# A change to a kernel

A Trainium2 kernel in raw Bass. Each change is traced through the code before it is run; then its result is given, and at the end why.

## The inputs

From the reference program:

~~~python
D_MODEL = 1024
BATCH = 1
SEQ = 512
DEPTH = 2
N_EVEN = (DEPTH + 1) // 2
N_ODD = DEPTH // 2
D_FF = 2816
MIX_WIDTH = D_MODEL
HALF = MIX_WIDTH // 2
CONV_WIDTH = 4
RG_WIDTH = HALF
RG_BLOCKS = 8
RG_BLK = RG_WIDTH // RG_BLOCKS
RG_C = 8.0
ML_HEADS = 4
ML_DH = HALF // ML_HEADS
ML_CHUNK = 64
ML_NORM_EPS = 1e-6
RK_WIDTH = HALF
RK_HEADS = 8
RK_DH = RK_WIDTH // RK_HEADS
RK_DECAY_LORA = 32
RK_A_LORA = 32
RK_G_LORA = 64
RK_NORM_EPS = 64e-5
GLA_HEADS = 4
GLA_DK = 64
GLA_DV = HALF // GLA_HEADS
GLA_GATE_LORA = 16
GLA_TAU = 16.0
GLA_CHUNK = 64
GLA_NORM_EPS = 1e-5
DEEPNORM_ALPHA = (2.0 * DEPTH) ** 0.25
DEEPNORM_BETA = (8.0 * DEPTH) ** -0.25
LN_EPS = 1e-5
EVEN_SIZES = (RG_WIDTH, RG_WIDTH, 2 * HALF, HALF, HALF, 2 * ML_HEADS)
EVEN_IN = sum(EVEN_SIZES)
RK_SIZES = (RK_WIDTH, RK_WIDTH, RK_WIDTH, RK_DECAY_LORA, RK_A_LORA, RK_G_LORA)
RK_IN = sum(RK_SIZES)
GLA_SIZES = (GLA_HEADS * GLA_DK, GLA_HEADS * GLA_DK, HALF, GLA_GATE_LORA, HALF)
GRID_W = 64
NA_KH = 8
def setup_inputs(seed=0):
    out = dict(first_inputs(seed))
    for name, value in second_inputs(seed + 1).items():
        if name != "x":
            out[name + "_2"] = value
    return out
def setup_inputs(seed=0):
    import zlib
    import numpy as np
    out = dict(_drawn_inputs(seed))
    spreads = {}
    factors = {'mem_norm_g_2': 2.716}
    for name, (base, spread) in spreads.items():
        noise = np.random.default_rng([zlib.crc32(name.encode()), seed]).standard_normal(out[name].shape)
        drawn = base * np.exp(spread * noise) if base else spread * noise
        out[name] = __import__('jax').numpy.asarray(drawn.astype(out[name].dtype))
    for name, factor in factors.items():
        out[name] = (out[name] * factor).astype(out[name].dtype)
    return out
~~~

## The kernel

This version passes the check below. Parts that the changes do not touch are left out, as marked.

~~~python
from contextlib import ExitStack, nullcontext
import numpy as np
import concourse.bass as bass
from concourse import mybir
from dataclasses import dataclass
F32 = mybir.dt.float32
F32R = mybir.dt.float32r
ALU = mybir.AluOpType
ACT = mybir.ActivationFunctionType
AX_X = mybir.AxisListType.X
P = 128
S = 512
D = 1024
KT = D // P
DEPTH = 2
DFF = 2816
FT = DFF // P
FH = FT // 2
CHUNK = 2 * KT * P
LOG_EXP = "natural_log_exp_and_others"
ALPHA = (2.0 * DEPTH) ** 0.25
LN_EPS = 1e-5
PRIME = 4
def stream_plan():
    plan = []
# ... lines 26 to 34 left out
class Signal:
    def __init__(self, sem, base=PRIME):
        self.sem, self.base = sem, base
    def at(self, n):
        return self.base + n
# ... lines 40 to 43 left out
    return w.reshape(KT, P, n, P).transpose(2, 1, 0, 3)
def tiles_out(w):
# ... lines 46 to 52 stand in the diff
    n = tiles.shape[0] // 2
    return tiles.reshape(n, 2, P, KT, P).transpose(0, 2, 1, 3, 4).reshape(n, P, CHUNK)
# ... lines 55 to 59 left out
def lay_out_weights(i):
    plan = stream_plan()
    out = np.zeros((len(plan), P, CHUNK), np.float32)
    at = 0
# ... lines 64 to 114 left out
    at, out = 0, {}
# ... lines 116 to 124 left out
        at = start[name]
# ... lines 126 to 135 left out
class Boundary:
    layer: int
    which: int
    scale: float
    banks: tuple
    used: tuple
    acc: object
# ... lines 143 to 148 stand in the diff
    def add(self, ins):
        self.n += 1
        ins.then_inc(self.sig.sem, 1)
        return self.n
    def wait(self, n=None):
        self.eng.wait_ge(self.sig.sem, self.sig.at(self.n if n is None else n))
# ... lines 155 to 174 left out
def program(nc, t):
    plan = stream_plan()
# ... lines 177 to 179 left out
    with ctx:
        def sb(name, shape, dt=F32, scope=ctx):
            return scope.enter_context(nc.sbuf_tensor(name, shape, dt))
# ... lines 183 to 187 left out
        raw = sb("raw", [P, 2, CHUNK])
        w_hi = sb("w_hi", [P, 2, CHUNK], F32R)
        w_lo = sb("w_lo", [P, 2, CHUNK], F32R)
        X = sb("X", [P, KT, S])
# ... lines 192 to 199 left out
        bank = [ctx.enter_context(nc.psum_tensor(f"bank{b}", [P, S], F32)) for b in range(8)]
# ... lines 201 to 203 left out
        raw_loaded = [ctx.enter_context(nc.semaphore(f"raw_loaded{s}")) for s in range(2)]
# ... lines 205 to 209 left out
        hi_ready, lo_ready, chunk_used = signal("hi_ready"), signal("lo_ready"), signal("chunk_used")
        psum_ready = signal("psum_ready")
        part_ready, part_free = signal("part_ready"), signal("part_free")
# ... lines 213 to 216 left out
        zsum_ready, mean_ready, centred = signal("zsum_ready"), signal("mean_ready"), signal("centred")
        lead_scaled, lead_shifted, var_ready = signal("lead_scaled"), signal("lead_shifted"), signal("var_ready")
        square_ready, square_used, scale_ready = signal("square_ready"), signal("square_used"), signal("scale_ready")
        scaled, x_ready, split_ready = signal("scaled"), signal("x_ready"), signal("split_ready")
        act_ready, product_ready, rounded = signal("act_ready"), signal("product_ready"), signal("rounded")
        rest_ready, z_ready = signal("rest_ready"), signal("z_ready")
# ... lines 223 to 240 left out
        def end_stage(**counts):
            for name, n in counts.items():
                signals[name].advance(n)
            stage_no[0] += 1
# ... lines 245 to 250 left out
        def split_hi(act, n0, i, u, size):
# ... lines 252 to 255 left out
        def split_lo(dve, n0, i, u, size):
            c, s = i * 2 + (n0 + u), (n0 + u) % 2
            dve.wait_ge(hi_ready.sem, c + (PRIME + 1))
            dve.tensor_tensor(w_lo[:, s, 0:size], raw[:, s, 0:size], w_hi[:, s, 0:size].bitcast(F32),
                              ALU.subtract).then_inc(lo_ready.sem, 1)
        def for_chunks(eng, n, body, unroll=2, peel=2):
# ... lines 262 to 270 left out
        def ahead(step, eng, n0, n, k):
            def body(i, u):
                if isinstance(i, int):
                    c = n0 + 2 * i + u + k
                    if c < n_chunks:
                        step(eng, c - c % 2, 0, c % 2, plan[c][1])
# ... lines 277 to 288 stand in the diff
            for _ in range(n):
                pe.matmul(bank[b][:, :], const["identity"], X[:, 0, :], start=True, stop=True)
        def x_parts():
            return (lambda k: x_hi[:, k, :]), (lambda k: x_lo[:, k, :])
        with nc.Block() as block:
            @block.sync
            def _(sp):
                for sig in signals.values():
                    sp.sem_inc(sig.sem, PRIME)
# ... lines 298 to 316 left out
        def stage_block(joined=False):
            if not joined:
                blocks.close()
                open_block[0] = blocks.enter_context(nc.Block())
            return nullcontext(open_block[0])
# ... lines 322 to 329 stand in the diff
                x = X[:, k, halves[t]]
                dve.tensor_tensor(x, x, bank[7 - t][:, 0:HS], ALU.subtract).then_inc(lead_shifted.sem, 1)
            def scale(t, k):
                x = X[:, k, halves[t]]
                dve.wait_ge(lead_shifted.sem, lead_shifted.at(t * KT + k + 1))
                dve.scalar_tensor_tensor(out=x, in0=x, scalar=col("ln_g", (nb.layer * 3 + nb.which) * KT + k),
                                         in1=stats[:, 0, halves[t]], op0=ALU.mult, op1=ALU.mult).then_inc(lead_scaled.sem, 1)
            for t in range(2):
                half_variance(dve, nb, t)
                centre(t, 0)
                for k in range(KT):
                    if k + 1 < KT:
                        centre(t, k + 1)
                    if k == 0:
                        dve.wait_ge(half_rstd[nb.p].sem, half_rstd[nb.p].at(2 * t + 2))
# ... lines 345 to 360 stand in the diff
                    bias = col("ln_b", (nb.layer * 3 + nb.which) * KT + k)
                    act.wait_ge(lead_scaled.sem, lead_scaled.at(q + 1))
                    act.activation(x_hi[:, k, halves[t]], x, ACT.Identity, bias=bias).then_inc(x_ready.sem, 1)
                    act.activation(x, x, ACT.Identity, bias=bias).then_inc(rounded.sem, 1)
# ... lines 365 to 378 stand in the diff
            act.activation(X[:, k, :], X[:, k, :], ACT.Identity, bias=col("ln_b", n), scale=col("ln_g", n))\
                .then_inc(x_ready.sem, 1)
            act.wait_ge(x_ready.sem, x_ready.at(k + 1))
# ... lines 382 to 388 stand in the diff
                pool.tensor_tensor(x_lo[:, k, t], X[:, k, t], x_hi[:, k, t].bitcast(F32),
                                   ALU.subtract).then_inc(split_ready.sem, 1)
        def lead_tensor(pe, n0):
            nb = norm[0]
            pe.wait_ge(lo_ready.sem, PRIME + n0 + 1)
            for t in range(2):
                xt, yt = (lambda k: x_hi[:, k, halves[t]]), (lambda k: x_lo[:, k, halves[t]])
# ... lines 396 to 412 stand in the diff
                act.wait_ge(x_loaded[k], 16)
                act.activation(x_hi[:, k, :], X[:, k, :], ACT.Copy).then_inc(rounded.sem, 1)
        def whole_lead_pool(pool):
            for k in range(KT):
                pool.wait_ge(rounded.sem, rounded.at(k + 1))
                pool.tensor_tensor(x_lo[:, k, :], X[:, k, :], x_hi[:, k, :].bitcast(F32),
                                   ALU.subtract).then_inc(split_ready.sem, 1)
        def whole_lead_tensor(pe, n0):
            pe.wait_ge(lo_ready.sem, PRIME + n0 + 1)
# ... lines 422 to 426 left out
            mm.then_inc(chunk_used.sem, 1)
        def lead_counts():
# ... lines 429 to 431 left out
            counts = dict(lead_scaled=n, lead_shifted=n, x_ready=n, rounded=n, split_ready=n)
            counts.update({f"{name}{norm[0].p}": c for name, c in LATE.items()})
            counts[f"half_psum{norm[0].p}"] += norm[0].used[0] is None
# ... lines 435 to 444 stand in the diff
            pe.matmul(bank[7][:, :], const["mean_d"], acc, start=True, stop=False)
            pe.wait_ge(square_used.sem, square_used.at(KT - 2))
            pe.matmul(bank[vb][:, :], const["mean_d"], accq, start=True, stop=False)
            pe.wait_ge(centred.sem, centred.at(KT))
            pe.matmul(bank[7][:, :], const["mean_d"], X[:, KT - 1, :], start=False, stop=True)
# ... lines 450 to 465 stand in the diff
            dve.tensor_tensor(stats[:, 0, :], bank[vb][:, :], stats[:, 1, :], ALU.subtract).then_inc(var_ready.sem, 1)
            dve.wait_ge(scale_ready.sem, scale_ready.at(2))
            dve.tensor_tensor(stats[:, 1, :], bank[7][:, :], stats[:, 0, :], ALU.mult)
        def square_scalar(act, k, accq, sq):
            act.wait_ge(centred.sem, centred.at(k + 1))
            if k > 2:
                act.wait_ge(square_used.sem, square_used.at(k - 2))
            act.activation(sq[:, k % 2, :] if k else accq, X[:, k, :], ACT.Square).then_inc(square_ready.sem, 1)
# ... lines 474 to 482 left out
        def half_sums(pe, nb, t):
            b = bank[7 - t]
            if t == 0:
                pe.wait_ge(part_ready.sem, part_ready.at(KT - 3))
                pe.wait_ge(square_used.sem, square_used.at(KT - 3))
            else:
                pe.wait_ge(half_centred[nb.p].sem, half_centred[nb.p].at(4))
            pe.wait_ge(half_part[nb.p].sem, half_part[nb.p].at(2 * t + 2))
            pe.matmul(b[:, 0:HS], const["mean_d"], nb.acc[:, halves[t]], start=True, stop=False, skip_group_check=True)
            pe.matmul(b[:, HS:S], const["mean_d"], nb.accq[:, halves[t]], start=False, stop=False, skip_group_check=True)
        def half_stats(pe, nb, t):
            b = bank[7 - t]
            pe.wait_ge(half_centred[nb.p].sem, half_centred[nb.p].at(2 * t + 2))
            pe.matmul(b[:, 0:HS], const["mean_d"], X[:, KT - 1, halves[t]], start=False, stop=True, skip_group_check=True)
            pe.wait_ge(half_squared[nb.p].sem, half_squared[nb.p].at(2 * t + 2))
            pe.matmul(b[:, HS:S], const["mean_d"], nb.sq[:, 1, halves[t]], start=False, stop=True,
                      skip_group_check=True).then_inc(half_means[nb.p].sem, 1)
        def half_tiles(pe, nb, tiles, hi, lo, first, c=None):
            part = lambda f, t: (lambda k: f(k)[:, halves[t]])
            for v, (s, at, ks) in enumerate(tiles):
                if c is not None:
# ... lines 504 to 524 stand in the diff
            if t == 0:
                dve.wait_ge(half_shifted[nb.p].sem, half_shifted[nb.p].at(v + 1))
                dve.wait_ge(half_psum[nb.p].sem, half_psum[nb.p].at(v + 1))
            elif nb.used[v] is None:
                dve.wait_ge(half_psum[nb.p].sem, half_psum[nb.p].at(3))
            else:
                dve.wait_ge(chunk_used.sem, PRIME + nb.used[v] + 1)
            dve.scalar_tensor_tensor(out=x, in0=bank[nb.banks[v]][:, halves[t]], scalar=nb.scale, in1=x,
                                     op0=ALU.mult, op1=ALU.add).then_inc(half_centred[nb.p].sem, 1)
# ... lines 534 to 544 left out
        def half_part_sum(pool, nb, t):
# ... lines 546 to 549 left out
            acc, accq = nb.acc[:, halves[t]], nb.accq[:, halves[t]]
            pool.tensor_tensor(acc, acc, X[:, KT - 2, halves[t]], ALU.add).then_inc(half_part[nb.p].sem, 1)
            pool.wait_ge(half_squared[nb.p].sem, half_squared[nb.p].at(2 * t + 1))
            pool.tensor_tensor(accq, accq, nb.sq[:, 0, halves[t]], ALU.add).then_inc(half_part[nb.p].sem, 1)
        def half_square(act, nb, t):
            act.wait_ge(half_means[nb.p].sem, half_means[nb.p].at(t + 1))
            act.activation(stats[:, 1, halves[t]], bank[7 - t][:, 0:HS], ACT.Square).then_inc(half_var[nb.p].sem, 1)
        def half_scale(act, nb, t):
            rstd, var, done = stats[:, 0, halves[t]], half_var[nb.p], half_rstd[nb.p]
            act.wait_ge(var.sem, var.at(2 * t + 2))
# ... lines 560 to 567 stand in the diff
            for k in range(1, n):
                pool.wait_ge(centred.sem, centred.at(k + 1))
                pool.wait_ge(part_ready.sem, part_ready.at(k - 1))
                pool.tensor_tensor(acc, acc if k > 1 else X[:, 0, :], X[:, k, :], ALU.add).then_inc(part_ready.sem, 1)
                pool.wait_ge(square_ready.sem, square_ready.at(k + 1))
                pool.wait_ge(square_used.sem, square_used.at(k - 1))
# ... lines 574 to 581 stand in the diff
            n0 = c_next[0]
            n1 = n0 + FT
            c_next[0] = n1 + 2 * KT
            scope = ExitStack()
            with scope:
                nm = f"f{stage_no[0]}_"
                g_hi = sb(nm + "g_hi", [P, FT, S], F32R, scope)
                g_lo = sb(nm + "g_lo", [P, FT, S], F32R, scope)
                silu = sb(nm + "silu", [P, 2, S], F32, scope)
                prod = sb(nm + "prod", [P, 2, S], F32, scope)
                acc, accq, sq, VB = prod[:, 0, :], prod[:, 1, :], silu, 3
                hi, lo = x_parts()
                late = not (l == DEPTH - 1 and which == 2)
# ... lines 595 to 601 stand in the diff
                        for_chunks(sp, FT, ahead(fetch, sp, n0, FT, 2))
                        for_chunks(sp, 2 * KT, ahead(fetch, sp, n1, 2 * KT, 2))
                    @block.tensor
                    def _(pe):
                        def gate_up(i, u):
                            s, j = (n0 + u) % 2, i * 2 + u
                            pe.wait_ge(lo_ready.sem, j + (PRIME + n0 + 1))
# ... lines 609 to 640 left out
                        if not late:
                            for v in range(2):
                                down(BEFORE // 2, v)
                            tail_tensor(pe, acc, accq, sq, VB)
                            return
                        g, h = (lambda k: g_hi[:, k, :]), (lambda k: g_lo[:, k, :])
# ... lines 647 to 655 stand in the diff
                        def rest(i, u):
                            j = i * 2 + u
                            act.wait_ge(chunk_used.sem, j + (PRIME + n0 + 1))
# ... lines 659 to 661 left out
                            act.activation(g_hi[:, j, :], prod[:, u, :], ACT.Copy).then_inc(rounded.sem, 1)
                        def body(i, u):
                            split(i, u)
# ... lines 665 to 671 stand in the diff
                            whole_lead_scalar(act)
                            split(0, 0)
# ... lines 674 to 682 left out
                        for j in range(2 * BEFORE, 2 * KT - late):
                            split2(j // 2, j % 2)
                            if j == 2 * BEFORE:
                                for k in range(BEFORE):
                                    square_scalar(act, k, accq, sq)
                        if not late:
                            for k in range(BEFORE, KT):
                                square_scalar(act, k, accq, sq)
# ... lines 691 to 696 stand in the diff
                    def _(dve):
                        split = ahead(split_lo, dve, n0, FT, 1)
# ... lines 699 to 704 left out
                        def body(i, u):
                            split(i, u)
# ... lines 707 to 713 stand in the diff
                            body(0, 0)
                            body(0, 1)
# ... lines 716 to 721 left out
                        for n in range(BEFORE if late else KT):
                            split2(n, 0)
                            split2(n, 1)
                            dve.wait_ge(chunk_used.sem, PRIME + n1 + 2 * n + 2)
# ... lines 726 to 728 left out
                            return
                        split2(BEFORE, 0)
# ... lines 731 to 738 stand in the diff
                            j = i * 2 + u
                            pool.wait_ge(rounded.sem, rounded.at(lead_tiles + 1) + j)
                            pool.tensor_tensor(g_lo[:, j, :], prod[:, u, :], g_hi[:, j, :].bitcast(F32),
                                               ALU.subtract).then_inc(rest_ready.sem, 1)
# ... lines 743 to 754 left out
        def mixer_out(l):
# ... lines 756 to 758 left out
            scope = ExitStack()
            with scope:
# ... lines 761 to 769 stand in the diff
                        for_chunks(sp, n, ahead(fetch, sp, n0, n, 2), peel=n)
                    @block.tensor
                    def _(pe):
                        for j in range(n):
                            u = j % 2
                            s = (n0 + u) % 2
                            pe.wait_ge(lo_ready.sem, PRIME + n0 + j + 1)
                            pe.wait_ge(z_ready.sem, z_ready.at(2 * j - 2))
                            if j == n - 1:
                                half_tiles(pe, nb, [(s, v * KT * P, range(KT)) for v in range(2)], hi, lo, True)
                                return
# ... lines 781 to 796 stand in the diff
                    def _(dve):
                        split = ahead(split_lo, dve, n0, n, 1)
                        for j in range(n - 1):
                            split(j // 2, j % 2)
                            for v in range(2):
                                if v == 0:
# ... lines 803 to 817 stand in the diff
            c_next[0] = n0 + EVEN_TILES // 2
            with ExitStack() as scope:
                arena = sb("even_arena", [P, 93 * 256], F32, scope)
                rate = sb("rg_rate", [P, 8], F32, scope)
                ucol = sb("ml_ucol", [P, S // P * 4], F32, scope)
                def at(kb, *shape, rows=P):
                    n = int(np.prod(shape))
                    ap = arena[0:rows, kb * 256:kb * 256 + n]
                    return ap.rearrange("p (a b) -> p a b", b=shape[-1])
# ... lines 827 to 834 left out
        def even_project(n0, at, U, QK, O, VT, fr, rate, ucol):
# ... lines 836 to 842 left out
            hi, lo = x_parts()
            GATES, RGG, VV, QKK, OO = 2, 3, 5, 7, 11
            with stage_block(True) as block:
# ... lines 846 to 889 left out
                def _(act):
                    ch = Chain(act, act_chain)
                    split = ahead(split_hi, act, n0, n, 1)
                    def leave(j, out, k, f):
                        act.wait_ge(chunk_used.sem, PRIME + n0 + j + 1)
# ... lines 895 to 897 left out
                    def sigmoids(k):
                        act.wait_ge(psum_ready.sem, psum_ready.at(k + 1))
                        b = 4 + 2 * (k % 2)
                        act.activation(R[:, k, :], bank[b][:, :], ACT.Sigmoid, bias=col("rg_ba", k))
                        act.activation(I[:, k, :], bank[b + 1][:, :], ACT.Sigmoid, bias=col("rg_bx", k)).then_inc(gates_ready.sem, 1)
                    def silu(k):
# ... lines 904 to 910 stand in the diff
                        if j == 0:
# ... lines 912 to 917 left out
                        elif j == GATES:
                            act.wait_ge(chunk_used.sem, PRIME + n0 + j + 1)
# ... lines 920 to 972 left out
                def _(dve):
                    ch = Chain(dve, dve_chain)
                    split = ahead(split_lo, dve, n0, n, 1)
# ... lines 976 to 992 left out
                    def rg_scan(k):
# ... lines 994 to 998 left out
                        dve.wait_ge(bank_free[0].sem, bank_free[0].at(3))
# ... lines 1000 to 1006 stand in the diff
                        if j < GATES:
# ... lines 1008 to 1059 left out
        def mlstm(at, U, QK, O, VT, fr, ucol):
            H4, ST = 4, S // P
            scale = float(P) ** -0.5
# ... lines 1063 to 1065 left out
            sq, rs = at(32, 2, S), at(36, 2, S)
# ... lines 1067 to 1228 left out
            end_stage(psum_ready=H4, score_ready=H4, weight_arg=H4, weight_ready=H4, inflow_ready=ST * H4, floor_ready=H4,
                      masked=ST * H4, attended=H4, gates_ready=H4, decay_ready=2 * H4, h_ready=H4, mean_ready=H4, centred=H4,
                      square_ready=H4, square_used=H4, scale_ready=2 * H4, y_ready=H4, rounded=H4, x_ready=4, rest_ready=H4,
                      dve_chain=2 * H4)
        def odd_mixer(l):
            n0 = c_next[0]
            c_next[0] = n0 + ODD_TILES // 2
            with ExitStack() as scope:
                arena = sb("odd_arena", [P, 99 * 256], F32, scope)
                def at(kb, *shape, rows=P):
                    n = int(np.prod(shape))
                    ap = arena[0:rows, int(kb * 256):int(kb * 256) + n]
                    return ap if len(shape) == 1 else ap.rearrange("p (a b) -> p a b", b=shape[1])
                RK = at(0, 13, S)
# ... lines 1243 to 1249 left out
        def gla(n0, at, RK, one_less, OG, GO, lora, scan_reset):
            n = ODD_TILES // 2
            C, NB, H4 = 64, S // P, 4
            NC = S // C
# ... lines 1254 to 1266 left out
            hi, lo = x_parts()
            dest = [(GQ, 0), (GQ, 1), (GK, 0), (GK, 1)] + [(GV, k) for k in range(4)] + [(GD, None)]
            dest += [(GO, k) for k in range(4)] + [(RK, 12)] + [(RK, k) for k in range(12)]
            with stage_block(True) as block:
                @block.sync
                def _(sp):
                    sp.wait_ge(lead_shifted.sem, lead_shifted.at(KT + 1))
                    sp.dma_start(gB[:, :], t["gla_gB"]).then_inc(loads_done, 16)
# ... lines 1275 to 1281 stand in the diff
                def _(pe):
                    def chunk(i, u):
                        s = (n0 + u) % 2
                        pe.wait_ge(lo_ready.sem, i * 2 + (PRIME + n0 + u + 1))
                        pe.wait_ge(bank_free[u].sem, bank_free[u].at(0) + i)
                        linear(pe, bank[2 * u][:, :], s, 0, range(KT), hi, lo)
                        linear(pe, bank[2 * u + 1][:, :], s, KT * P, range(KT), hi, lo).then_inc(chunk_used.sem, 1)
# ... lines 1289 to 1374 left out
                def _(act):
                    ch = Chain(act, act_chain)
                    split = ahead(split_hi, act, n0, n, 1)
# ... lines 1378 to 1389 left out
                    def copy_v(b):
                        act.wait_ge(vt_psum.sem, vt_psum.at(b + 1))
                        act.activation(VT[:, b, :], bank[(6, 7, 4, 5)[b]][:, :], ACT.Copy).then_inc(vt_ready.sem, 1)
                    def copy_head(h):
# ... lines 1394 to 1400 stand in the diff
                        if j <= 6:
                            leave(j)
                        if j == 5:
                            act.wait_ge(psum_ready.sem, psum_ready.at(1))
# ... lines 1405 to 1435 left out
                def _(dve):
                    ch = Chain(dve, dve_chain)
                    split = ahead(split_lo, dve, n0, n, 1)
# ... lines 1439 to 1445 stand in the diff
                    def shift(j):
                        dve.wait_ge(chunk_used.sem, PRIME + n0 + j + 1)
                        for v in range(2):
# ... lines 1449 to 1454 left out
                            last = dve.scalar_tensor_tensor(
# ... lines 1456 to 1524 left out
        def rwkv(at, RK, one_less, OG, GO, lora, reset):
            C, NB, H8 = 32, S // P, 8
            NC = S // C
# ... lines 1528 to 1532 left out
            last = at(54, 4, NC)
# ... lines 1534 to 1539 left out
        def rwkv_features(at, RK, one_less, KD, BI, BV, last, masks, kappa, lora, reset):
            C = 32
            A, CUM, SQ, CE = at(72, 4, S), at(80, 4, S), at(88, 2, S), at(92, 2, S)
# ... lines 1543 to 1546 left out
            with stage_block() as block:
# ... lines 1548 to 1613 left out
                def _(dve):
                    ch = Chain(dve, dve_chain)
                    def early(k):
                        r, key, sq = RK[:, k, :], RK[:, 4 + k, :], SQ[:, k % 2, :]
# ... lines 1618 to 1671 left out
        def rwkv_solve(at, KD, BI, TT, low, OG, GO):
# ... lines 1673 to 1677 left out
            sq, rs = at(88, 2, S), at(92, 2, S)
# ... lines 1679 to 1767 left out
            end_stage(masked=2 * NB, score_ready=2 * NB, dve_chain=3 + 2 * (C - 1), mean_ready=H4, centred=H4,
                      square_ready=H4, square_used=H4, scale_ready=2 * H4, y_ready=H4, h_ready=H4, rounded=H4, rest_ready=H4)
        def rwkv_chunks(at, RK, KD, BI, TT, last, strict, incl):
# ... lines 1771 to 1783 left out
            with stage_block() as block:
                @block.tensor
                def _(pe):
# ... lines 1787 to 1803 left out
                    def before(b):
# ... lines 1805 to 1852 left out
                    def output(b):
# ... lines 1854 to 1856 left out
                        for h in TURNS:
                            pe.matmul(o(h, slice(0, P)), VT[:, cells(h)], A2[:, h, :], start=h % 4 == 0, stop=False,
                                      skip_group_check=True)
# ... lines 1860 to 2083 left out
        def finish_scalar(act, work, n, b, after=0):
# ... lines 2085 to 2088 left out
        def finish_pool(pool, work, after=0):
# ... lines 2090 to 2094 left out
        def finish_tensor(pe, work, after=0):
# ... lines 2096 to 2236 left out
        def attend(l, Q, KM, VM, o_hi, o_lo, work, factor):
            NP, NG = KT // 2, 12
# ... lines 2239 to 2267 left out
            with ExitStack() as scope:
                VB = sb(f"t{l}_vb", [P, 3, 4, P], F32, scope)
# ... lines 2270 to 2860 left out
        at = 64 * (b % 2)
# ... lines 2862 to 2865 left out
    tile, first = np.arange(4), np.array([0, 8, 24, 32])
# ... lines 2867 to 2872 left out
        at = np.broadcast_to(kr - r + 7, seen.shape), np.where(seen, key - col + 15, 0)
# ... lines 2874 to 2912 left out
~~~

## The check

Each version is built for the chip and then run in the instruction-level simulator with its race detector on. The run must end, and the outputs must be finite and agree with the reference within bounds. A version can fail by a data race, a semaphore race, a deadlock, NaN or inf, wrong values, a read of memory that it has not written, or a refusal by the build. The simulator fills memory that was never written with NaN and refuses most reads of bytes that still belong to an earlier tile.

## Change 1, to the kernel above

~~~diff
--- before.py
+++ after.py
@@ -46,7 +46,7 @@
     return w.reshape(2, FH, P, KT, P).transpose(3, 0, 2, 1, 4).reshape(2 * KT, P, FH * P)
 def last_tiles_together(pieces):
     n = len(pieces)
-    return pieces[[*range(n - 4), n - 4, n - 2, n - 3, n - 1]]
+    return pieces[[*range(n - 4), n - 3, n - 1, n - 4, n - 2]]
 def pad_cols(w, n):
     return np.pad(w, ((0, 0), (0, n - w.shape[1])))
 def pairs(tiles):
@@ -143,6 +143,9 @@
     accq: object
     sq: object
     p: int
+    early: tuple = ()
+    gone: int = 0
+    one_early: bool = False
 class Chain:
     def __init__(self, eng, sig):
         self.eng, self.sig, self.n = eng, sig, 0
@@ -277,12 +280,15 @@
                 else:
                     step(eng, n0 + k, i, u, plan[n0][1])
             return body
+        def wide(g, k):
+            return g[:, k:k + 4, :].rearrange("p a b -> p (a b)")
         def linear(pe, out, s, at, kts, hi, lo, first=True, last=True, group=True):
+            wh, wl = (w_hi[:, s, :], w_lo[:, s, :]) if isinstance(s, int) else s
             for n, k in enumerate(kts):
                 w = slice(at + n * P, at + n * P + P)
-                pe.matmul(out, w_hi[:, s, w], hi(k), start=first and n == 0, stop=False, skip_group_check=not group)
-                pe.matmul(out, w_hi[:, s, w], lo(k), start=False, stop=False, skip_group_check=not group)
-                mm = pe.matmul(out, w_lo[:, s, w], hi(k), start=False, stop=last and n == len(kts) - 1,
+                pe.matmul(out, wh[:, w], hi(k), start=first and n == 0, stop=False, skip_group_check=not group)
+                pe.matmul(out, wh[:, w], lo(k), start=False, stop=False, skip_group_check=not group)
+                mm = pe.matmul(out, wl[:, w], hi(k), start=False, stop=last and n == len(kts) - 1,
                                skip_group_check=not group)
             return mm
         def warm(pe, b, n):
@@ -322,8 +328,20 @@
         norm = [None]
         HS = S // 2
         halves = (slice(0, HS), slice(HS, S))
-        def one_chunk(step, eng, c):
-            step(eng, c - c % 2, 0, c % 2, plan[c][1])
+        def early_hi(act, nb, c, v):
+            act.wait_ge(raw_loaded[c % 2], (c // 2 + 1) * 16)
+            act.wait_ge(chunk_used.sem, PRIME + nb.gone)
+            act.activation(nb.early[v][0], raw[:, c % 2, :], ACT.Copy).then_inc(hi_ready.sem, 1)
+        def early_lo(dve, nb, c, v):
+            dve.wait_ge(hi_ready.sem, PRIME + c + 1)
+            dve.tensor_tensor(nb.early[v][1], raw[:, c % 2, :], nb.early[v][0].bitcast(F32),
+                              ALU.subtract).then_inc(lo_ready.sem, 1)
+        def third_hi(act, c):
+            act.wait_ge(raw_loaded[c % 2], (c // 2 + 1) * 16)
+            act.wait_ge(chunk_used.sem, PRIME + c - 3)
+            act.activation(w_hi[:, c % 2, :], raw[:, c % 2, :], ACT.Copy).then_inc(hi_ready.sem, 1)
+        def third_lo(dve, c):
+            split_lo(dve, c - c % 2, 0, c % 2, CHUNK)
         def lead_vector(dve, n0):
             nb = norm[0]
             def centre(t, k):
@@ -345,16 +363,17 @@
                     scale(t, k)
                     if t == 0 and k == 0:
                         half_residual(dve, nb, 1, 0)
-                    elif t == 0 and k == 1:
-                        one_chunk(split_lo, dve, n0)
+                    elif t == 0 and k == 2 and nb.one_early:
+                        early_lo(dve, nb, n0 + 1, 1)
+                    elif t == 0 and k == 4:
                         half_residual(dve, nb, 1, 1)
-                if t == 0:
-                    one_chunk(split_lo, dve, n0 + 1)
+            third_lo(dve, n0 + 2)
         def lead_scalar(act, n0):
             nb = norm[0]
             half_square(act, nb, 0)
             half_scale(act, nb, 0)
-            one_chunk(split_hi, act, n0)
+            if nb.one_early:
+                early_hi(act, nb, n0 + 1, 1)
             for t in range(2):
                 for k in range(KT):
                     x, q = X[:, k, halves[t]], t * KT + k
@@ -365,14 +384,13 @@
                     if t == 0:
                         if k == 0:
                             square_half(act, nb, 1, 0)
-                        elif k == 2:
+                        elif k == 4:
                             square_half(act, nb, 1, 1)
-                        elif k == 4:
+                        elif k == 6:
                             half_square(act, nb, 1)
-                        elif k == 5:
-                            one_chunk(split_hi, act, n0 + 1)
                         elif k == 7:
                             half_scale(act, nb, 1)
+            third_hi(act, n0 + 2)
         def lead_gain(act, k):
             n = (norm[0].layer * 3 + norm[0].which) * KT + k
             act.wait_ge(lead_shifted.sem, lead_shifted.at(k + 1))
@@ -382,7 +400,7 @@
         def lead_pool(pool):
             nb = norm[0]
             for q in range(2 * KT):
-                if q == 1:
+                if q == 2:
                     half_part_sum(pool, nb, 1)
                 k, t = q % KT, halves[q // KT]
                 pool.wait_ge(rounded.sem, rounded.at(q + 1))
@@ -396,17 +414,17 @@
                 for k in range(KT):
                     pe.wait_ge(split_ready.sem, split_ready.at(t * KT + k + 1))
                     for v in range(2):
-                        mm = linear(pe, bank[v][:, halves[t]], n0 % 2, (v * KT + k) * P, [k], xt, yt, first=k == 0,
+                        mm = linear(pe, bank[v][:, halves[t]], nb.early[0], (v * KT + k) * P, [k], xt, yt, first=k == 0,
                                     last=k == KT - 1, group=False)
-                    if t == 0 and k == 2:
-                        half_sums(pe, nb, 1)
-                        half_stats(pe, nb, 1)
+                if t == 0:
+                    half_sums(pe, nb, 1)
+                    half_stats(pe, nb, 1)
                 if t == 1:
                     mm.then_inc(chunk_used.sem, 1)
                 else:
                     pe.wait_ge(lo_ready.sem, PRIME + n0 + 2)
                 for v in range(2):
-                    mm = linear(pe, bank[2 + v][:, halves[t]], (n0 + 1) % 2, v * KT * P, range(KT), xt, yt, group=False)
+                    mm = linear(pe, bank[2 + v][:, halves[t]], nb.early[1], v * KT * P, range(KT), xt, yt, group=False)
             mm.then_inc(chunk_used.sem, 1)
         def whole_lead_scalar(act):
             for k in range(KT):
@@ -435,10 +453,10 @@
             return counts
         SHIFT = 4
         BEFORE = 6
-        def shift_tensor(pe, acc):
+        def shift_tensor(pe, acc, shift=SHIFT):
             if norm[0] is None:
                 pe.wait_ge(loads_done, 48)
-            pe.wait_ge(zsum_ready.sem, zsum_ready.at(SHIFT - 1))
+            pe.wait_ge(zsum_ready.sem, zsum_ready.at(shift - 1))
             pe.matmul(bank[6][:, :], const["mean_d"], acc, start=True, stop=True).then_inc(mean_ready.sem, 1)
         def tail_tensor(pe, acc, accq, sq, vb):
             pe.wait_ge(part_ready.sem, part_ready.at(KT - 2))
@@ -450,16 +468,16 @@
             pe.wait_ge(square_ready.sem, square_ready.at(KT))
             pe.matmul(bank[vb][:, :], const["mean_d"], sq[:, (KT - 1) % 2, :], start=False, stop=True)\
                 .then_inc(mean_ready.sem, 1)
-        def centre_vector(dve, n, scale, b):
+        def centre_vector(dve, n, scale, b, before=BEFORE, shift=SHIFT):
             dve.scalar_tensor_tensor(out=X[:, n, :], in0=b[:, :], scalar=scale, in1=X[:, n, :],
                                      op0=ALU.mult, op1=ALU.add).then_inc(z_ready.sem, 1)
-            if n < BEFORE - 1:
+            if n < before - 1:
                 return
-            if n == BEFORE - 1:
+            if n == before - 1:
                 dve.wait_ge(mean_ready.sem, mean_ready.at(1))
-            for k in range(BEFORE) if n == BEFORE - 1 else [n]:
+            for k in range(before) if n == before - 1 else [n]:
                 dve.wait_ge(z_ready.sem, z_ready.at(k + 1))
-                dve.scalar_tensor_tensor(out=X[:, k, :], in0=bank[6][:, :], scalar=-float(KT / SHIFT), in1=X[:, k, :],
+                dve.scalar_tensor_tensor(out=X[:, k, :], in0=bank[6][:, :], scalar=-float(KT / shift), in1=X[:, k, :],
                                          op0=ALU.mult, op1=ALU.add).then_inc(centred.sem, 1)
         def tail_vector(dve, vb):
             dve.wait_ge(var_ready.sem, var_ready.at(1))
@@ -504,21 +522,21 @@
                     pe.wait_ge(lo_ready.sem, PRIME + c + v + 1)
                 linear(pe, bank[nb.banks[v]][:, 0:HS], s, at, ks, part(hi, 0), part(lo, 0), first=first, last=True,
                        group=False).then_inc(half_psum[nb.p].sem, 1)
+            half_sums(pe, nb, 0)
             for v, (s, at, ks) in enumerate(tiles):
                 pe.wait_ge(half_centred[nb.p].sem, half_centred[nb.p].at(v + 1))
-                out, n = bank[nb.banks[v]][:, HS:S], len(ks) // 2 + 2
+                out, n = bank[nb.banks[v]][:, HS:S], 3
                 mm = linear(pe, out, s, at, ks[:n], part(hi, 1), part(lo, 1), first=first, last=False, group=False)
                 if v == 0:
-                    half_sums(pe, nb, 0)
                     half_stats(pe, nb, 0)
                 mm = linear(pe, out, s, at + n * P, ks[n:], part(hi, 1), part(lo, 1), first=False, last=True, group=False)
                 if nb.used[v] is None:
                     mm.then_inc(half_psum[nb.p].sem, 1)
                 else:
                     mm.then_inc(chunk_used.sem, 1)
-        def half_shift(dve, nb):
+        def half_shift(dve, nb, shift=SHIFT):
             for k in (KT - 2, KT - 1):
-                dve.scalar_tensor_tensor(out=X[:, k, :], in0=bank[6][:, :], scalar=-float(KT / SHIFT), in1=X[:, k, :],
+                dve.scalar_tensor_tensor(out=X[:, k, :], in0=bank[6][:, :], scalar=-float(KT / shift), in1=X[:, k, :],
                                          op0=ALU.mult, op1=ALU.add).then_inc(half_shifted[nb.p].sem, 1)
         def half_residual(dve, nb, t, v):
             x = X[:, KT - 2 + v, halves[t]]
@@ -560,8 +578,8 @@
             act.activation(rstd, rstd, ACT.Ln, bias=col("eps_deepnorm")).then_inc(done.sem, 1)
             act.wait_ge(done.sem, done.at(2 * t + 1))
             act.activation(rstd, rstd, ACT.Exp, scale=-0.5).then_inc(done.sem, 1)
-        def sums_pool(pool, acc, accq, sq, n=KT - 1):
-            for k in range(1, SHIFT):
+        def sums_pool(pool, acc, accq, sq, n=KT - 1, shift=SHIFT):
+            for k in range(1, shift):
                 pool.wait_ge(z_ready.sem, z_ready.at(k + 1))
                 pool.wait_ge(zsum_ready.sem, zsum_ready.at(k - 1))
                 pool.tensor_tensor(acc, acc if k > 1 else X[:, 0, :], X[:, k, :], ALU.add).then_inc(zsum_ready.sem, 1)
@@ -574,8 +592,8 @@
                 pool.tensor_tensor(accq, accq, sq[:, k % 2, :], ALU.add).then_inc(square_used.sem, 1)
         NORM = dict(zsum_ready=SHIFT - 1, mean_ready=2, centred=KT, square_ready=KT, square_used=KT - 2, part_ready=KT - 2,
                     var_ready=2, scale_ready=2, z_ready=KT)
-        EARLY = dict(zsum_ready=SHIFT - 1, mean_ready=1, centred=BEFORE, square_ready=BEFORE, square_used=KT - 3,
-                     part_ready=KT - 3, z_ready=BEFORE)
+        EARLY = dict(zsum_ready=SHIFT - 1, mean_ready=1, centred=KT - 2, square_ready=KT - 2, square_used=KT - 3,
+                     part_ready=KT - 3, z_ready=KT - 2)
         LATE = dict(half_psum=2, half_shifted=2, half_centred=4, half_squared=4, half_part=4, half_means=2, half_var=4,
                     half_rstd=4)
         def swiglu(l, which):
@@ -595,7 +613,8 @@
                 joined = norm[0] is not None
                 lead_tiles = 2 * KT if joined else KT
                 c6 = n1 + 2 * KT - 4
-                nb = Boundary(l, which, 0.5 / ALPHA, (4, 5), (c6 + 2, c6 + 3), acc, accq, sq, 1 - norm[0].p if joined else 0)
+                nb = Boundary(l, which, 0.5 / ALPHA, (4, 5), (c6 + 2, c6 + 3), acc, accq, sq, 1 - norm[0].p if joined else 0,
+                              tuple((wide(g_hi, k), wide(g_lo, k)) for k in (FH, FH + 4)), c6 + 2, True)
                 with stage_block(joined) as block:
                     @block.sync
                     def _(sp):
@@ -647,9 +666,9 @@
                         for v in range(2):
                             pe.wait_ge(lo_ready.sem, PRIME + c6 + v + 1)
                             pe.wait_ge(z_ready.sem, z_ready.at(BEFORE - 1 + v))
-                            linear(pe, bank[4 + v][:, :], (c6 + v) % 2, 0, range(0, FH), g, h, last=False, group=False)\
+                            linear(pe, bank[4 + v][:, :], (c6 + v) % 2, 0, range(FH, FT), g, h, last=False, group=False)\
                                 .then_inc(chunk_used.sem, 1)
-                        half_tiles(pe, nb, [((c6 + v) % 2, 0, range(FH, FT)) for v in range(2)], g, h, False, c6 + 2)
+                        half_tiles(pe, nb, [((c6 + v) % 2, 0, range(0, FH)) for v in range(2)], g, h, False, c6 + 2)
                     @block.scalar
                     def _(act):
                         split = ahead(split_hi, act, n0, FT, 1)
@@ -665,7 +684,6 @@
                             rest(i, u)
                         if joined:
                             lead_scalar(act, n0)
-                            split(0, 1)
                             rest(0, 0)
                             rest(0, 1)
                         else:
@@ -691,6 +709,7 @@
                             tail_scalar(act)
                             return
                         act.preload_act_table_set(LOG_EXP)
+                        early_hi(act, nb, n1 + 2 * KT, 0)
                         for v in range(2):
                             square_half(act, nb, 0, v)
                     @block.vector
@@ -707,7 +726,6 @@
                             rest(i, u)
                         if joined:
                             lead_vector(dve, n0)
-                            split(0, 1)
                             rest(0, 0)
                             rest(0, 1)
                         else:
@@ -731,8 +749,9 @@
                         half_shift(dve, nb)
                         split2(BEFORE, 1)
                         split2(BEFORE + 1, 0)
-                        for v in range(2):
-                            half_residual(dve, nb, 0, v)
+                        half_residual(dve, nb, 0, 0)
+                        early_lo(dve, nb, n1 + 2 * KT, 0)
+                        half_residual(dve, nb, 0, 1)
                     @block.gpsimd
                     def _(pool):
                         def body(i, u):
@@ -761,9 +780,14 @@
                 nm = f"o{stage_no[0]}_"
                 sq = sb(nm + "sq", [P, 2, S], F32, scope)
                 sums = sb(nm + "sums", [P, 2, S], F32, scope)
+                sb(nm + "below", [P, 14 * 256], F32, scope)
+                early_his = sb(nm + "early_hi", [P, 2, CHUNK], F32R, scope)
+                sb(nm + "between", [P, 28 * 256], F32, scope)
+                early_los = sb(nm + "early_lo", [P, 2, CHUNK], F32R, scope)
+                early = tuple((early_his[:, v, :], early_los[:, v, :]) for v in range(2))
                 acc, accq = sums[:, 0, :], sums[:, 1, :]
                 hi, lo = x_parts()
-                nb = Boundary(l, 1, 1.0 / ALPHA, (2, 3), (None, n0 + n - 1), acc, accq, sq, 1 - norm[0].p)
+                nb = Boundary(l, 1, 1.0 / ALPHA, (2, 3), (None, n0 + n - 1), acc, accq, sq, 1 - norm[0].p, early, n0)
                 with stage_block() as block:
                     @block.sync
                     def _(sp):
@@ -781,16 +805,18 @@
                             linear(pe, bank[2 * u][:, :], s, 0, range(KT), hi, lo).then_inc(psum_ready.sem, 1)
                             linear(pe, bank[2 * u + 1][:, :], s, KT * P, range(KT), hi, lo)\
                                 .then_inc(chunk_used.sem, 1)
-                            if 2 * j + 2 == BEFORE:
-                                shift_tensor(pe, acc)
+                            if j == 1:
+                                shift_tensor(pe, acc, 2)
                     @block.scalar
                     def _(act):
                         split = ahead(split_hi, act, n0, n, 1)
                         for j in range(n - 1):
                             split(j // 2, j % 2)
                         act.preload_act_table_set(LOG_EXP)
-                        for k in range(BEFORE):
+                        for k in range(KT - 2):
                             square_scalar(act, k, accq, sq)
+                            if k >= KT - 4:
+                                early_hi(act, nb, n0 + n + k - KT + 4, k - KT + 4)
                         for v in range(2):
                             square_half(act, nb, 0, v)
                     @block.vector
@@ -803,15 +829,17 @@
                                     dve.wait_ge(psum_ready.sem, psum_ready.at(j + 1))
                                 else:
                                     dve.wait_ge(chunk_used.sem, PRIME + n0 + j + 1)
-                                centre_vector(dve, 2 * j + v, 1.0 / ALPHA, bank[2 * (j % 2) + v])
-                        half_shift(dve, nb)
+                                centre_vector(dve, 2 * j + v, 1.0 / ALPHA, bank[2 * (j % 2) + v], 4, 2)
+                        half_shift(dve, nb, 2)
+                        for v in range(2):
+                            early_lo(dve, nb, n0 + n + v, v)
                         for v in range(2):
                             half_residual(dve, nb, 0, v)
                     @block.gpsimd
                     def _(pool):
-                        sums_pool(pool, acc, accq, sq, KT - 2)
+                        sums_pool(pool, acc, accq, sq, KT - 2, 2)
                         half_part_sum(pool, nb, 0)
-            end_stage(psum_ready=n - 1, **EARLY)
+            end_stage(psum_ready=n - 1, **{**EARLY, "zsum_ready": 1})
             norm[0] = nb
         def even_mixer(l):
             n0 = c_next[0]
@@ -904,7 +932,6 @@
                         act.wait_ge(qk_ready.sem, qk_ready.at(k + 1))
                         act.activation(QK[:, k, :], QK[:, k, :], ACT.Silu)
                     lead_scalar(act, n0)
-                    split(0, 1)
                     for j in range(n):
                         if j > 1:
                             split(j // 2, j % 2)
@@ -1000,7 +1027,6 @@
                         ch.wait()
                         dve.tensor_tensor(U[:, k, :], U[:, k, :], RG[:, k, :], ALU.mult).then_inc(y_ready.sem, 1)
                     lead_vector(dve, n0)
-                    split(0, 1)
                     for j in range(n):
                         if j > 1:
                             split(j // 2, j % 2)
@@ -1275,7 +1301,7 @@
                     sp.dma_start(reset[:, :], t["masks"][:, S:2 * S]).then_inc(loads_done, 16)
                     sp.dma_start(mask[:, :], t["masks"][:, 2 * S + 2 * P:2 * S + 3 * P]).then_inc(loads_done, 16)
                     for_chunks(sp, n, ahead(fetch, sp, n0, n, 2))
-                    sp.wait_ge(lead_shifted.sem, lead_shifted.at(2 * KT))
+                    sp.wait_ge(lead_shifted.sem, lead_scaled.at(2 * KT))
                     sp.dma_start(lora[:, :], t["rk_lora"]).then_inc(loads_done, 16)
                     sp.dma_start(scan_reset[:, :], t["masks"][:, 0:S]).then_inc(loads_done, 16)
                 @block.tensor
@@ -1394,7 +1420,6 @@
                         act.wait_ge(attended.sem, attended.at(h + 1))
                         act.activation(OG[:, h, :], bank[4 + h][:, :], ACT.Copy)
                     lead_scalar(act, n0)
-                    split(0, 1)
                     for j in range(n):
                         if j > 1:
                             split(j // 2, j % 2)
@@ -1439,7 +1464,6 @@
                     mu = cols[:, col_at["rk_mu"]:col_at["rk_mu"] + 13]
                     ka = cols[:, col_at["rk_k_a"]:col_at["rk_k_a"] + 4]
                     lead_vector(dve, n0)
-                    split(0, 1)
                     ch.add(dve.tensor_scalar(one_less[:, 0:13], mu, -1.0, 1.0, ALU.mult, ALU.add))
                     ch.add(dve.tensor_scalar(one_less[:, 13:17], ka, -1.0, 1.0, ALU.mult, ALU.add))
                     ch.wait()
~~~

### Trace

1. The diff, hunk by hunk.
- `last_tiles_together`: order of the last four pieces.
- `Boundary`: `early`, `gone`, `one_early`.
- `wide`, and `linear` taking either a slot or a pair of APs.
- `one_chunk` goes; `early_hi/lo` and `third_hi/lo` come (raw, w_hi, w_lo, hi_ready, lo_ready, chunk_used).
- `lead_vector`, `lead_scalar`: weight splits moved, t=1 work moved to k=4, 4, 6, 7.
- `lead_pool`: `half_part_sum` at q=2.
- `lead_tensor`: early weights; `half_sums/half_stats` for t=1 moved out of the k loop.
- `shift`/`before` parameters; EARLY counts.
- `half_tiles`: `half_sums` earlier, n=3.
- `swiglu`: early buffers in g_hi/g_lo rows 11..18, halves swapped, `split(0,1)` removed.
- `mixer_out`: pads, early buffers, shift 2.
- Even and odd mixers: `split(0,1)` removed; the `gla` DMA wait takes `lead_scaled.at`.

2. Do the swapped pieces match the swapped ranges? Pieces n-4, n-3, n-2, n-1 are (tile 6, h0), (6, h1), (7, h0), (7, h1). The new order is 6h1, 7h1, 6h0, 7h0. `swiglu` now feeds `range(FH, FT)` to chunks c6, c6+1 and `range(0, FH)` to c6+2, c6+3. They match.

3. Is early chunk 0 in `swiglu` written while g is still read? The `wide` view is 4×512 = 2048 = CHUNK elements. `early_hi` waits `PRIME + nb.gone` = PRIME + c6+2, which chunk c6+1 raises. Rows 11..18 are last read by chunks c6 and c6+1, and the Trainium skill's TensorE page says matmuls start and complete in program order. `early_lo` follows through hi_ready. Closed by that wait.

4. Does the hi/lo numbering stay in step without `split(0, 1)`? That call split chunk n0+2; `third_hi(act, n0 + 2)` and `third_lo` now do so once. `third_hi` waits PRIME + n0-1, raised by chunk n0-2, the last user of that w_hi slot since n0 and n0+1 use early buffers. The loops go on with chunk n0+3. Counts agree.

5. `mixer_out` offsets: sq 4 KiB, sums 4, below 14 put early_hi at 22..38 KiB; between 28 puts early_lo at 66..82. In `swiglu`, g_hi rows 11..18 are 22..38 KiB and g_lo rows 11..18 are 66..82. The layouts agree, given the same scope base. The mixer arenas' own placements are in left-out lines, so nothing is claimed there.

6. `shift` 2: `sums_pool` makes one zsum increment, the tensor engine waits `zsum_ready.at(1)`, and end_stage advances 1. The pool sum of tiles 0 and 1 is scaled by -8/2. `centre_vector` with before=4 waits for mean 1 at n=3, after the j=1 `shift_tensor`. Consistent.

7. `sp.wait_ge(lead_shifted.sem, lead_scaled.at(2 * KT))` mixes two names. `lead_counts` advances both by the same n and no other printed stage advances either, so the value equals the old one.

8. The lead's order, the most shuffled part. Is the t=1 statistics chain still reachable? Trace ScalarE with t=0:
- k=0..5: wait `lead_scaled.at(k+1)`, write x_hi, write x with `then_inc(rounded.sem, 1)`. At k=0 `square_half(act, nb, 1, 0)`, at k=4 `square_half(act, nb, 1, 1)`.
- k=6: the same two activations bring rounded to 7, then `half_square(act, nb, 1)`.
- k=7: only then the activation that brings rounded to 8.

`half_square` begins with `act.wait_ge(half_means[nb.p].sem, half_means[nb.p].at(t + 1))`, so t=1 needs at(2).

9. Who raises half_means to 2? Only `half_stats` increments it, once per t. The t=0 increment came from `half_tiles` in the previous stage; LATE advances the base by 2 only through `lead_counts`, after the lead. The second increment must come from `half_stats(pe, nb, 1)` in `lead_tensor`.

10. Where does the tensor engine reach it? Before, it was `if t == 0 and k == 2:` inside the k loop. Now `if t == 0:` stands at the indentation of `for k in range(KT):`, so it runs after k=7. Each k starts with `pe.wait_ge(split_ready.sem, split_ready.at(t * KT + k + 1))`; with t=0, k=7 that is at(8).

11. Who raises split_ready to 8? `lead_pool` at q=7, after `pool.wait_ge(rounded.sem, rounded.at(q + 1))`, rounded.at(8). Rounded 8 is the ScalarE activation of k=7, queued behind the wait of step 8.

12. Can anything break the ring? ScalarE waits half_means 2; the tensor engine issues it only past split_ready 8; GpSimd gives that only past rounded 8; ScalarE gives that only past half_means 2. The Trainium skill states these queues are FIFO, TensorE pulling forward only weight loads, so no wait is overtaken. Could rounded have slack? In the lead it is incremented once per (t, k), and the tile rests come after `lead_scalar`. No slack exists. The old code had no ring: squares at k=2, tensor at k=2, `half_square` at k=4, which needed split_ready 3 only.

13. VectorE alone is not stuck first: `half_residual` at k=0 and k=4 needs only the previous stage's matmuls, and `early_lo` needs `early_hi`, issued before the ScalarE loop. The ring is reached on every schedule by the first joined lead, the one after the first `swiglu`.

14. Weighing: the weight buffers, piece order and counts close where printed. The four-step ring in `lead_scalar`, `lead_tensor` and `lead_pool` is certain and depends on no timing. The forecast is a hang in the first lead that takes a late boundary, ScalarE standing at `half_square(act, nb, 1)`.

Verdict before the run: it deadlocks (chance of passing: 3 in 100).

### Result

The version deadlocked.

~~~text
DeadlockException: Deadlock detected!
simulate(): machine quiescent with 41 timeline(s) still parked — deadlock:
  core 0 I-1372: parked on SemWait { wait: SyncWait { sync_type: semaphore, id: 139, ant_name: Some("lead_shifted"), wait_mode: sem_ge_imm, wait_value: Some(13), wait_reg: None }, receive_overhead_ns: 0 }
  core 0 I-1461: parked on SemWait { wait: SyncWait { sync_type: semaphore, id: 146, ant_name: Some("split_ready"), wait_mode: sem_ge_imm, wait_value: Some(20), wait_reg: None }, receive_overhead_ns: 29 }
  core 0 I-2259: parked on SemWait { wait: SyncWait { sync_type: semaphore, id: 129, ant_name: Some("half_means0"), wait_mode: sem_ge_imm, wait_value: Some(6), wait_reg: None }, receive_overhead_ns: 8 }
[cut]
~~~

## Trying a fix

Step 12 found this ring. half_means0 at 6 is base 4 plus 2, ScalarE's `half_square(act, nb, 1)`; split_ready at 20 is base 12 plus 8, TensorE's last t=0 tile. The repair must issue rounded 8 first; moving `half_square` to k=7 keeps `lead_tensor`'s new order.

~~~diff
--- before.py
+++ after.py
@@ -387,7 +387,6 @@
                         elif k == 4:
                             square_half(act, nb, 1, 1)
-                        elif k == 6:
+                        elif k == 7:
                             half_square(act, nb, 1)
-                        elif k == 7:
                             half_scale(act, nb, 1)
             third_hi(act, n0 + 2)
~~~

ScalarE now issues the activation for rounded 8 before it waits for half_means, so GpSimd can reach split_ready 8 and TensorE `half_stats(pe, nb, 1)`. `half_squared` 4 is already issued at k=4, and `half_scale` still follows `half_square`. No count or space changes. The remaining risk is a fault hidden behind the first lead, most likely in the early buffers' overlap with left-out arena placements; a pass is still more likely. Chance of passing: 82 in 100.

The patched version passed the check.

The run confirms that the ring is gone and that no hidden fault shows; the patched version was not run on a chip. The patch cures the fault and gives up only the square's place at k=6, before the k=7 activations. "The repair must issue rounded 8 first" is false: `half_stats(pe, nb, 1)` back in the t=0 loop, at k=6 for instance, needs only split_ready 7. The split_ready base of 12 rests partly on left-out lines.

## Why change 1 failed

A wait may stand on an in-order engine only if no increment that its producer needs is queued behind it on that engine. The rule follows from the code's waits and the Trainium skill's in-order queues: ScalarE FIFO, matmuls in program order. Before the change, `half_stats` stood inside the k loop, two trips ahead of `half_square`, which protected these lines. A chip would hang too; not run.

The trace in hindsight. The forecast was right. Steps 8 to 12 decided it, and they hold. Step 1's list errs: `half_scale(act, nb, 1)` stood at k=7 before the change too and was not moved. Step 5 left the mixer arenas' placement open because those lines are not printed. The patched version keeps the weight buffers, piece order, shift counts and the `gla` wait of steps 2 to 7 unchanged, so the simulator found no fault in them; that says nothing about the chip.

To carry over. When a producer is moved later on one engine, out of a loop for instance, and its consumer waits on another, count which increments the producer now needs, through other engines too, and whether those that the consumer's engine issues come before its wait.
